# A change to a kernel

A Trainium2 kernel in raw Bass. Each change is traced through the code before it is run; then its result is given, and at the end why.

## The inputs

From the reference program:

~~~python
D_MODEL = 1024
BATCH = 1
SEQ = 256
DEPTH = 2
N_MIXERS = 2
SB_HEADS = 16
SB_HEAD_DIM = D_MODEL // SB_HEADS
Q_BLOCK = 128
D_RNN = (D_MODEL * 5) // 4
LRU_BLOCKS = 10
LRU_BLOCK_W = D_RNN // LRU_BLOCKS
CONV_W = 4
LRU_C = 8.0
D_FF = ((8 * D_MODEL // 3 + 127) // 128) * 128
N_SUB = 3
MACARON_W = 0.5
EPS = 1e-6
N_SB_LAYERS = (DEPTH + 1) // 2
N_LRU_LAYERS = DEPTH // 2
DEPTH_2 = 4
CHUNK = 64
N_MIXERS_2 = 3
MLA_HEADS = 16
QK_NOPE = 64
QK_ROPE = 32
V_HEAD = 64
Q_LORA = 384
KV_LORA = 256
ROPE_THETA = 10000.0
CONV_WIDTH = 31
POOL_WINDOWS = (2, 4, 8, 16)
POOL_GROUPS = len(POOL_WINDOWS)
D_FF_2 = 4 * D_MODEL
NORM_EPS = 1e-6
NEG_INF = -1e30
_first_inputs = second_inputs
_narrow_inputs = second_inputs
_drawn_inputs = setup_inputs
def setup_inputs(seed=0):
    out = dict(first_inputs(seed))
    for name, value in second_inputs(seed + 1).items():
        if name != "x":
            out[name + "_2"] = value
    return out
def setup_inputs(seed=0):
    import zlib
    import numpy as np
    out = dict(_drawn_inputs(seed))
    spreads = {}
    factors = {'lru_b_r': 4.537}
    for name, (base, spread) in spreads.items():
        noise = np.random.default_rng([zlib.crc32(name.encode()), seed]).standard_normal(out[name].shape)
        drawn = base * np.exp(spread * noise) if base else spread * noise
        out[name] = __import__('jax').numpy.asarray(drawn.astype(out[name].dtype))
    for name, factor in factors.items():
        out[name] = (out[name] * factor).astype(out[name].dtype)
    return out
~~~

## The kernel

This version passes the check below. Parts that the changes do not touch are left out, as marked.

~~~python
from contextlib import ExitStack
import numpy as np
import concourse.bass as bass
from concourse import mybir
F32 = mybir.dt.float32
F32R = mybir.dt.float32r
I32 = mybir.dt.int32
ALU = mybir.AluOpType
ACT = mybir.ActivationFunctionType
AX_X = mybir.AxisListType.X
P = 128
D = 1024
S = 256
# ... lines 14 to 16 left out
DR = 1280
NB = DR // P
# ... lines 19 to 46 left out
class Counts:
    def __init__(self):
        self.n = {}
    def get(self, what):
        return self.n.get(what, 0)
    def add(self, what, by):
        self.n[what] = self.get(what) + by
    def next(self, what):
        self.add(what, 1)
        return self.get(what) - 1
# ... lines 57 to 65 left out
def build(nc, t, out, stop=None):
    ctx = ExitStack()
    def sb(name, shape, dt=F32):
        return ctx.enter_context(nc.sbuf_tensor(name, shape, dt))
    def sem(name):
        return ctx.enter_context(nc.semaphore(name))
    with ctx:
# ... lines 73 to 87 left out
        ident = sb("ident", [P, P])
# ... lines 89 to 91 left out
        lsp = sb("lsp", [P, 6, NB])
# ... lines 93 to 142 left out
        def z_banks(m):
            return bk[:, 2 * (m % 3):2 * (m % 3) + 2, 0:384]
# ... lines 145 to 147 left out
        v = place([("lw", [P, 2 * NB, P], F32), ("lg", [P, NB, S], F32), ("lxb", [P, NB, XP], F32),
                   ("lxc", [P, NB, S], F32), ("lri", [P, NB, 2, S], F32)])
        lg, lxb, lxc, lw, lri = (v[n] for n in ("lg", "lxb", "lxc", "lw", "lri"))
        v = place([("more_hi", [P, NB - KD, S], F32R), ("more_lo", [P, NB - KD, S], F32R)])
# ... lines 152 to 160 left out
        v = place([("cu", [P, KD, UP], F32), ("cacc", [P, KD, S], F32), ("stack", [P, KD, 4, XS], F32),
                   ("quads", [P, 2, FOURS, 4, Q], F32), ("wrows", [P, 2, P], F32), ("wcols", [P, FOURS * Q], F32)])
        cu, cacc, stack, quads, wrows, wcols = (
            v[n] for n in ("cu", "cacc", "stack", "quads", "wrows", "wcols"))
# ... lines 165 to 187 left out
        bk = ctx.enter_context(nc.psum_tensor("bk", [P, 8, 512], F32))
# ... lines 189 to 197 left out
        turn_done = sem("turn_done")
        turn_read = sem("turn_read")
# ... lines 200 to 245 left out
        v_ready = sem("v_ready")
# ... lines 247 to 306 left out
        for n, kind in enumerate(kinds):
            groups = list(range(grp, min(grp + GROUPS.get(kind, 0), len(kinds))))
            late = stages[-1]["groups"][-1] if n and stages[-1]["groups"] else None
            stages.append(dict(kind=kind, n=n, c=c, w=w, hid=hid, groups=groups, late=late, nth=kinds[:n].count(kind)))
            c, w, hid, grp = c + CHUNKS[kind], w + WJOBS[kind], hid + PAIRS.get(kind, 0), grp + len(groups)
# ... lines 312 to 343 left out
                return [(lambda o: o[:, 0:2 * QL], lambda r: r[:, h * 2 * QL:(h + 1) * 2 * QL])]
            if c < 2:
                n, wide, at, cw = 2, KVL + ROPE, h * 2 * (KVL + ROPE), KVL + 2 * ROPE
                e = KVL
            else:
                n, wide, at, cw = (2 - h) * 4, NOPE + ROPE, h * 8 * (NOPE + ROPE), P
                e = NOPE
            o3 = lambda o: o[:, 0:n * cw].rearrange("p (a b) -> p a b", b=cw)
            r3 = lambda r: r[:, at:at + n * wide].rearrange("p (a b) -> p a b", b=wide)
            f = ROPE // 2
            return [(lambda o: o3(o)[:, :, 0:wide], lambda r: r3(r)),
                    (lambda o: o3(o)[:, :, wide:wide + f], lambda r: r3(r)[:, :, e + f:e + ROPE]),
                    (lambda o: o3(o)[:, :, wide + f:wide + ROPE], lambda r: r3(r)[:, :, e:e + f])]
        def sq_pair(q):
            return (sig, ev)[q // 2][:, q % 2, :, :]
        def sq_of(j):
            return sq_pair(j // 2)[:, j % 2, :]
        def mod_out(w):
            return bk[:, 4 * (w % 2) + 1, S:S + MODC // P]
        MEAN_CONV = 2 * sum(z["kind"] == "mla" for z in stages[:8]) + 1
        X_END = 4 * len(kinds) + 4
        def lru_t(n):
            return tmp[:, n, :] if n < KD else sig[:, 0, n - KD, :]
        def mod_of(g):
            return (t["mod_w"][g // 3], g % 3 * MODC) if g < 6 else (t["ada_w_2"][(g - 6) // 2], (g - 6) % 2 * MODC)
        def mod_bias(g):
            return col("mod_b", 24 * g, 24) if g < 6 else col("ada_b_2", 24 * (g - 6), 24)
        def is_free(eng, w, i=0):
            eng.wait_ge(bank_free[w % 2], w // 2 + 1 + i)
        def is_read(eng, w, i=0):
            eng.wait_ge(bank_free[w % 2], w // 2 + 2 + i)
        def is_done(eng, c, i=0):
            eng.wait_ge(piece_used, OPS + 2 * c + 8 * i)
        def job_banks(w, n=4, width=S):
            return bk[:, 4 * (w % 2):4 * (w % 2) + n, 0:width]
        def turned_x(w, j):
# ... lines 380 to 385 stand in the diff
            return bk[:, 4 * (w % 2):4 * (w % 2) + 4, :].rearrange("p b n -> p (b n)")[:, 0:n]
        block = ctx.enter_context(nc.Block())
        @block.sync
        def _(sp):
            def chunk(c, src, view, i=0):
                sp.wait_ge(lo_ready, 2 * c + 2 + 8 * i)
                sp.dma_start(view(raw[:, c % RAWS, :]), src).then_inc(landed[c % RAWS], 16)
            def plain(c, w, kt, n, col0, i=0):
                chunk(c, w[kt * P:(kt + n) * P, :][:, bass.ds(col0, 512)].rearrange("(k p) m -> p k m", p=P),
                      lambda r: r[:, 0:n * 512].rearrange("p (k m) -> p k m", m=512), i)
            def some(c, w, kt, n, col0, wide):
                chunk(c, w[kt * P:(kt + n) * P, col0:col0 + wide].rearrange("(k p) m -> p k m", p=P),
                      lambda r: r[:, 0:n * wide].rearrange("p (k m) -> p k m", m=wide))
            def narrow(c, w, col0, i=0):
                chunk(c, w[:, bass.ds(col0, 256)].rearrange("(k p) m -> p k m", p=P),
                      lambda r: r.rearrange("p (k m) -> p k m", m=256), i)
            for name, count in vec[:2]:
                sp.dma_start(rows[ROW[name]:ROW[name] + count, 0, :], vectors[name][:, :]).then_inc(c_loaded, 16)
            for u in range(UNITS):
                if u >= FIRSTS:
                    sp.wait_ge(mod_used, 2 + u - FIRSTS + 1)
                w, at = mod_of(0)
                sp.dma_start(first_mod[:, u % FIRSTS, :], w[u // 2 * P:u // 2 * P + P, at + u % 2 * MODW:at + (u % 2 + 1) * MODW])\
                    .then_inc(first_landed[u % FIRSTS], 16)
            for st in stages:
                c = st["c"]
                if st["kind"] == "ffn1":
                    wg, wd = t["ffn_w_gu"][st["n"] // 3, st["n"] % 3 // 2], t["ffn_w_down"][st["n"] // 3, st["n"] % 3 // 2]
                    with sp.Fori(0, 5) as i:
                        for b in range(4):
                            narrow(c + b, wg, (2 * i + b // 2) * 256 + b % 2 * F1, i)
                    for b in range(2):
                        narrow(c + 20 + b, wg, 10 * 256 + b * F1)
                    for m in range(2):
                        for k in range(6):
                            plain(c + 22 + 6 * m + k, wd, 4 * k, min(4, 22 - 4 * k), 512 * m)
                elif st["kind"] == "sb":
# ... lines 423 to 427 left out
                elif st["kind"] == "lru":
                    for b in range(10):
# ... lines 430 to 439 left out
                        if b == 1:
                            is_done(sp, c)
                            for g, name in enumerate(("lru_w_r", "lru_w_i")):
                                sp.dma_start(lw[:, g * NB:(g + 1) * NB, :], t[name][0].rearrange("n k j -> k n j"))\
# ... lines 444 to 483 left out
        def _(pool):
# ... lines 485 to 526 left out
            pool.memset(ident[:, :], 0.0).then_inc(pool_step, 1)
            pool.wait_ge(pool_step, 1)
            pool.affine_select(out=ident[:, :], in_=ident[:, :], compare_op=ALU.not_equal, fill=1.0, base=0,
# ... lines 530 to 558 left out
            for st in stages:
# ... lines 560 to 590 left out
                elif st["kind"] == "conv":
# ... lines 592 to 595 left out
                    pool.memset(wrows[:, :, :], 0.0).then_inc(wrows_zero, 1)
                    pool.wait_ge(wrows_zero, 2)
                    taps = t["conv_w_dw_2"][0]
                    for f in range(FOURS):
                        n = min(4, WIDTH - 4 * f)
                        pool.dma_start(wrows[Q * (f % 4):Q * (f % 4) + Q, f // 4, 0:Q * n].rearrange("p (i c) -> p i c", c=Q),
# ... lines 602 to 649 left out
                elif st["kind"] == "lru":
                    pool.memset(lxb[:, :, 0:TAPS - 1], 0.0).then_inc(xb_zero, 1)
                    for n in range(NB):
# ... lines 653 to 655 left out
                    for n in range(NB):
# ... lines 657 to 662 left out
        def _(act):
# ... lines 664 to 687 left out
            def partly(i, o, bias=None):
                act.wait_ge(ss_ready, k.get("ss"))
                act.wait_ge(pre_ready, k.get("pre"))
# ... lines 691 to 693 left out
            def tokens_inverse(i, o, bias=None):
                act.wait_ge(ss_ready, k.get("ss"))
                act.wait_ge(pre_ready, k.get("pre"))
# ... lines 697 to 730 left out
            def root(w, scale=1.0):
                inverse_root(job_flat(w, S), scale)
# ... lines 733 to 754 left out
            def y_square(g, w, i):
# ... lines 756 to 760 left out
                if i >= 2:
                    act.wait_ge(ss_ready, k.get("ss"))
# ... lines 763 to 769 left out
            def y_tail(g, w, c):
                act.preload_act_table_set("natural_log_exp_and_others")
                act.wait_ge(t_ready, 4 * g + 2)
                act.wait_ge(ss_ready, k.get("ss"))
# ... lines 774 to 782 left out
            def heads_out(n, bank=4):
                if n >= 0 and n % 2 == 0 and n // 2 < HEADS // 2:
                    act.wait_ge(o_done, k.next("o") + 1)
                    act.activation(a_hi[:, n // 2, :], bk[:, bank + n // 2 % 2, 0:S], ACT.Copy).then_inc(ohi_ready, 1)
            act.dma_start(x[:, :, :], t["x"][0].rearrange("(b p) d -> p b d", p=P)).then_inc(x_landed, 16)
            act.wait_ge(consts, 1)
            act.wait_ge(turn_read, 1)
# ... lines 790 to 796 left out
            act.wait_ge(turn_read, 2)
            act.activation(lsp[:, 0, :], col("lru_lambda", 0, NB), ACT.Abs).then_inc(cact_ready, 1)
# ... lines 799 to 803 left out
            for st in stages:
# ... lines 805 to 815 left out
                if st["kind"] == "ffn2":
                    def relu(w, c, i, e):
                        is_done(act, c + 1 + e, i)
                        act.activation(sig[:, e, :, :], job_banks(w)[:, 2 * e:2 * e + 2, :], ACT.Relu).then_inc(sig_ready, 1)
# ... lines 820 to 835 left out
                elif st["kind"] == "mla":
# ... lines 837 to 842 left out
                    act.activation(sq_pair(0), job_banks(w, 2), ACT.Square).then_inc(sq_ready, 2)
                    pieces(p + 6, p + 8)
                    inverse_root(job_banks(w)[:, 3, :], D / KVL)
# ... lines 846 to 850 left out
                    act.activation(sq_pair(1), job_banks(w + 1, 2), ACT.Square).then_inc(sq_ready, 2)
                    act.activation(sq_pair(2)[:, 0, :], job_banks(w + 1)[:, 2, :], ACT.Square).then_inc(sq_ready, 1)
                    act.activation(cn[:, 0:3, :], job_banks(w + 1, 3), ACT.Copy).then_inc(cq_out, 1)
# ... lines 854 to 856 left out
                    inverse_root(job_banks(w + 1)[:, 3, :], D / QL)
                    for b in range(2):
                        kv_job = w + 2 + 2 * b
                        act.wait_ge(kv_done, 4 * nth + 2 * b + 1)
                        for e in range(2):
                            ins = act.activation(kf[0:NOPE, 8 * b + e:8 * b + 8:2, :],
                                                 job_banks(kv_job)[NOPE * e:NOPE * e + NOPE], ACT.Copy)
# ... lines 864 to 867 left out
                        act.activation(mvt[:, :, 512 * b:512 * b + 512], job_banks(kv_job + 1, 2, 512), ACT.Copy)\
# ... lines 869 to 873 left out
                    for b in range(4):
# ... lines 875 to 877 left out
                        act.activation(qf[0:NOPE, 4 * b:4 * b + 4, :], job_banks(w + 6 + b)[0:NOPE], ACT.Copy)\
# ... lines 879 to 882 left out
                    o0 = k.get("o")
                    m0, zb, ob = HEADS // 2 * nth, 4 * (w % 2), 4 - 4 * (w % 2)
                    for m in range(HEADS // 2 + 4):
                        if m < HEADS // 2:
# ... lines 887 to 889 left out
                            for n in (2 * m, 2 * m + 1):
                                for a in range(2):
                                    s = slice(P * a, P + 2 * P * a)
                                    ins = act.activation(two(mp, m)[:, n % 2, s], bk[:, zb + 2 * (m % 2) + n % 2, s], ACT.Exp,
# ... lines 894 to 898 left out
                        if 2 <= m < HEADS // 2 + 2:
# ... lines 900 to 903 left out
                            act.activation(mpt[:, 2 * (h % 2):2 * (h % 2) + 2, :], bk[:, ob:ob + 2, 0:384], ACT.Copy)\
# ... lines 905 to 910 left out
                elif st["kind"] == "conv":
                    for b in range(4):
                        pieces(p + 4 + 4 * b, p + 8 + 4 * b)
                        is_done(act, c + 1 + 2 * b)
                        for e in range(2):
                            ins = act.activation(sig[:, b % 2, e, :], job_banks(w + b)[:, e, :], ACT.Sigmoid,
# ... lines 917 to 945 left out
                elif st["kind"] == "ffn1":
                    n = st["hid"]
                    def gated(w, slot, pair, i=0):
                        act.activation(sig[:, slot, :, :], job_banks(w, 2), ACT.Silu).then_inc(sig_ready, 1)
# ... lines 950 to 965 left out
                elif st["kind"] == "sb":
                    for b in range(4):
                        pieces(p + 4 + 4 * b, p + 8 + 4 * b)
                        is_done(act, c + 2 + 2 * b)
                        act.activation(qk[:, 4 * b:4 * b + 4, :], job_banks(w + b), ACT.Copy,
                                       scale=DH ** -0.5 if b < 2 else 1.0).then_inc(bank_free[(w + b) % 2], 1)
                        if b == 2:
                            act.wait_ge(later_made, 1)
                            act.activation(ident_r[:, :], ident[:, :], ACT.Copy)
                            act.activation(sb_mr[:, :], sb_m[:, :], ACT.Copy).then_inc(mask_ready, 1)
                    for b in range(2):
                        pieces(p + 20 + 4 * b, p + 24 + 4 * b)
                        is_done(act, c + 10 + 2 * b)
                        act.activation(vt[:, :, 512 * b:512 * b + 512], job_banks(w + 4 + b, 2, 512), ACT.Copy)\
# ... lines 980 to 1001 left out
                elif st["kind"] == "lru":
                    for b in range(5):
                        pieces(p + 4 + 4 * b, p + 8 + 4 * b)
                        is_done(act, c + 2 + 2 * b)
                        banks = job_banks(w + b)
# ... lines 1007 to 1021 left out
                    for n in range(NB):
                        act.wait_ge(ri_done, n + 1)
                        ri = bk[:, (4 * ((w + 3) % 2) + n) % 8, :]
# ... lines 1025 to 1027 left out
                    for n in range(NB):
# ... lines 1029 to 1032 left out
                    for n in range(NB):
                        act.wait_ge(v_ready, n + 1)
# ... lines 1035 to 1040 left out
        def _(pe):
# ... lines 1042 to 1054 left out
            def by_feature(w, act_from=None):
                def go(wh, wl, xh, xl, first, last):
                    if first and act_from is not None:
                        first_feature([(job_banks(w)[:, m, :], wh[:, P * m:P * m + P], wl[:, P * m:P * m + P])
                                       for m in range(4)], act_from)
                        return None
                    for m in range(4):
                        o = job_banks(w)[:, m, :]
# ... lines 1063 to 1068 left out
            def by_token(w):
                def go(wh, wl, xh, xl, first, last):
                    for b in range(2):
                        o = job_banks(w, 2, 512)[:, b, :]
# ... lines 1073 to 1078 left out
            def job(c, w, i, xs, kt0, kts, ready, outs=None, tail=None):
                is_free(pe, w, i)
# ... lines 1081 to 1099 left out
            def keep_busy(bank, n):
                for _ in range(n):
                    pe.matmul(bank[:, 0:P], one1[:, :], one1[:, :], start=True, stop=True)
            def turn_x(w):
                n = 5 * k.next("passages")
                for b in range(2):
                    for j in range(KD):
# ... lines 1107 to 1110 left out
                        ins = pe.transpose(turned_x(w, j)[:, P * b:P * b + P], xt[:, b, P * j:P * j + P], ident[:, :])
# ... lines 1112 to 1121 left out
            def first_gate_up(c, w, act_from, early):
                if not early:
                    gate_up(c, w, 0, act_from=act_from)
                    return
                is_free(pe, w)
                for q in range(2):
                    p = 2 * c + q
                    pe.wait_ge(lo_ready, 2 * RAWS + p + 3)
                    for r in range(4):
                        f = 4 * q + r
                        if f == 0:
                            first_feature([(job_banks(w)[:, m, :], *(z[:, (p + m // 2 * 2) % OPS, P * (m % 2):P * (m % 2) + P]
# ... lines 1134 to 1136 left out
                        for m in range(4):
                            o, s = job_banks(w)[:, m, :], 256 * r + P * (m % 2)
# ... lines 1139 to 1143 left out
            def gate_up(c, w, i, second=None, act_from=None):
                is_free(pe, w, i)
                for q in range(4):
                    p = 2 * c + q
                    pe.wait_ge(lo_ready, 2 * RAWS + p + 1 + 8 * i)
                    for r in range(4):
                        f = q % 2 * 4 + r
                        if act_from is not None and q == 0 and f == 0:
                            first_feature([(job_banks(w)[:, m, :], *(z[:, p % OPS, P * m:P * m + P] for z in (w_hi, w_lo)))
                                           for m in range(2)], act_from)
                            continue
                        if act_from is not None and q < 2:
                            pe.wait_ge(act_ready, act_from + f + 1)
                        for m in range(2):
                            o = job_banks(w)[:, q // 2 * 2 + m, :]
                            wh, wl = (z[:, p % OPS, 256 * r + P * m:256 * r + P * m + P] for z in (w_hi, w_lo))
                            pe.matmul(o, wh, a_hi[:, f, :], start=(f == 0), stop=False)
                            pe.matmul(o, wh, a_lo[:, f, :], start=False, stop=False)
                            ins = pe.matmul(o, wl, a_hi[:, f, :], start=False, stop=(f == KD - 1))
                    ins.then_inc(piece_used, 1)
                    if second is not None and q == 1:
                        second()
            def mean(w, src, n, ready=None):
                is_free(pe, w)
                for j in range(n):
# ... lines 1169 to 1172 left out
                    ins = pe.matmul(job_flat(w, S), ones[:, :], src(j), start=(j == 0), stop=(j == n - 1))
# ... lines 1174 to 1177 left out
            def heads_of(m, v, wts, ready, bank=4):
                pe.wait_ge(*ready)
                if m >= 2:
                    pe.wait_ge(oact_ready, k.get("oact") + m - 1)
                for a in range(2):
                    for e in range(2):
                        o, h = bk[DH * e:DH * e + DH, bank + m % 2, :], 2 * m + e
# ... lines 1185 to 1192 left out
            def turn(w, blocks):
                is_free(pe, w)
                for j, b in enumerate(blocks):
                    r = b.shape[0]
                    ins = pe.transpose(job_flat(w, 2048)[:, P * j:P * j + r], b, ident[0:r, 0:r])
                ins.then_inc(turn_done, 1)
                k.add("turn", 1)
            def mod_sum(g, w):
                is_free(pe, w)
# ... lines 1202 to 1206 left out
                k.add("turn", 1)
            def turned():
                pe.wait_ge(turn_read, k.get("turn"))
# ... lines 1210 to 1212 left out
            turn(0, [rows[0:2 * KD, 0, :]])
            turned()
            pe.wait_ge(loaded, 16 * NLOADS)
            turn(0, [rows[0:min(P, NROW - P * j), j, :] for j in range(1, NPT)])
            turned()
            pe.wait_ge(pos_ready, 1)
            pe.wait_ge(consts, 4)
            for j in range(2):
                pe.matmul(bk[:, 0, j:j + 1], rrow[:, j, :], one1[0:1, 0:1], start=True, stop=True)
            pe.matmul(bk[:, 2, 0:S], one1[0:1, :], pos_f[:, :], start=True, stop=True).then_inc(rope_in, 1)
            turn_x(0)
            mod_sum(0, 0)
            turned()
            pe.wait_ge(rope_read, 1)
            for st in stages:
# ... lines 1228 to 1232 left out
                elif g:
                    is_free(pe, w)
                    keep_busy(job_banks(w)[:, 3, :], 16 if after(g) == "post" else 6)
                if g:
                    turn_x(w)
                turned()
                nq = act_base[g]
                act_in = lambda f: (act_ready, nq + f + 1)
                first_in = lambda f: act_in(f) if f else (ahi_ready, KD * k.get("ahi") + 1)
                if st["kind"] == "ffn2":
                    first_gate_up(c, w, nq, early(g))
                    turned()
                    gate_up(c + 2, w + 1, 0)
                    with pe.Fori(1, 4) as i:
                        for b in range(2):
                            gate_up(c + 2 * b, w + b, i)
                    job(c + 16, w + 8, 0, H, 0, F2 // P, lambda f: (hid_ready, 2 + st["hid"] + f // 2 + 1), by_token(w + 8))
                    job(c + 24, w + 9, 0, H, 0, F2 // P, None, by_token(w + 9), tail=True)
                elif st["kind"] == "mla":
                    C = (lambda f: cn_hi[:, f, :], lambda f: cn_lo[:, f, :])
                    nc_ = 3 * st["nth"]
                    def by_columns(w, starts):
                        def go(p, r, f, xs, first, last):
                            wh, wl = (z[:, p % OPS, :] for z in (w_hi, w_lo))
                            xh, xl = (z(f) for z in xs)
                            for m, a in enumerate(starts(r)):
                                o = job_banks(w)[:, m, :]
# ... lines 1260 to 1270 left out
                    for n, (width, starts) in enumerate(((KVL + 2 * ROPE, (0, P, KVL - NOPE)), (QL, (0, P, 2 * P)))):
                        is_free(pe, w + n)
                        go = by_columns(w + n, lambda r: [r * width + a for a in starts])
                        for q in range(4):
                            p = 2 * (c + 2 * n) + q
                            pe.wait_ge(lo_ready, 2 * RAWS + p + 1)
                            for r in range(2):
                                if n == 0 and q + r == 0:
                                    first_feature([(job_banks(w)[:, m, :], w_hi[:, p % OPS, a:a + P], w_lo[:, p % OPS, a:a + P])
# ... lines 1280 to 1285 left out
                            if n and q == 0:
                                c_mean(job_banks(w)[:, 3, :], [sq_pair(0)[:, j, :] for j in range(2)])
                        turned()
                    pe.wait_ge(cn_ready, nc_ + 1)
                    for b in range(2):
                        p = 2 * (c + 4 + b)
                        j = w + 2 + 2 * b
                        is_free(pe, j)
                        for r in range(2):
# ... lines 1295 to 1297 left out
                            for m in range(4):
                                o, s = job_banks(j)[:, m, :], slice(P * m, P * m + P)
# ... lines 1300 to 1303 left out
                        is_free(pe, j + 1)
                        if b == 0:
                            c_mean(job_banks(w + 1)[:, 3, :], [sq_pair(1 + j // 2)[:, j % 2, :] for j in range(3)])
                        for a in range(2):
                            for r in range(2):
                                wh, wl = (z[:, (p + r) % OPS, 512:] for z in (w_hi, w_lo))
                                xh, xl = (z(3 + r)[:, P * a:P * a + P] for z in C)
                                o = job_banks(j + 1, 2, 512)[:, a, :]
# ... lines 1312 to 1317 left out
                    for b in range(4):
                        is_free(pe, w + 6 + b)
# ... lines 1320 to 1326 left out
                                ins = go(p, r, 2 * q + r, C, q == 0 and r == 0, q == 1)
                            ins.then_inc(piece_used, 1)
                    is_read(pe, w + 8)
                    pe.wait_ge(kr_ready, nth + 1)
                    m0, zb, ob = HEADS // 2 * nth, 4 * (w % 2), 4 - 4 * (w % 2)
                    def later_keys(z):
                        return z.rearrange("p (b q) -> p b q", q=P // 2)[:, 1:6:4, :]
                    for m in range(HEADS // 2 + 4):
                        if m < HEADS // 2:
                            pe.wait_ge(qf_ready, 4 * nth + m // 2 + 1)
                            if m >= 2:
                                pe.wait_ge(p_ready, m0 + m - 1)
                            for e in range(2):
                                n, o = 2 * m + e, bk[:, zb + 2 * (m % 2) + e, 0:384]
                                pe.matmul(o[:, 0:P], qf[:, n, 0:P], kf[:, n, 0:P], start=True, stop=True)
                                pe.matmul(o[:, P:384], qf[:, n, P:S], kf[:, n, :], start=False, stop=True, skip_group_check=True)
                                ins = pe.matmul(later_keys(o), unseen_r[:, 0:P], later_keys(unseen_r[:, P:512]), start=False, stop=True,
                                                skip_group_check=True)
                            ins.then_inc(s_done, 1)
                        if 2 <= m < HEADS // 2 + 2:
                            h = m - 2
                            if h == 0:
                                is_read(pe, w + 9)
                            pe.wait_ge(pn_ready, m0 + h + 1)
                            if h >= 1:
                                pe.wait_ge(pt_ready, m0 + h)
                            for e in range(2):
                                for a in range(3):
                                    ins = pe.transpose(bk[:, ob + e, P * a:P * a + P],
                                                       two(mp, h)[:, e, P * a:P * a + P], ident[:, :])
                            ins.then_inc(pt_done, 1)
                        if m >= 4:
                            h = m - 4
                            heads_of(h, mvt, [mpt[:, 2 * (h % 2) + e, :] for e in range(2)], (pt_ready, m0 + h + 1), ob + 2)
                    pe.wait_ge(oact_ready, k.get("oact"))
                    job(c + 10, w + 10, 0, A, 0, KD, None, by_token(w + 10))
# ... lines 1363 to 1377 stand in the diff
                    def part_mean(js, last=False):
                        for j in js:
                            pe.wait_ge(conv_act, j + 1)
                            ins = pe.matmul(job_flat(w + 5, S), ones[:, :], cacc[:, j, :], start=(j == 0),
                                            stop=(last and j == js[-1]))
                        if last:
                            ins.then_inc(mean_done, 1)
                    is_free(pe, w + 4)
                    for n in range(KD):
                        if n == 4:
                            is_free(pe, w + 5)
                        if n == KD - 1:
                            part_mean(range(4))
                        if n % 2 == 0:
                            pe.wait_ge(stacked[n // 2], 16 * 16)
                        pe.wait_ge(quads_made, n + 1)
                        for f in range(FOURS):
                            for j in range(4):
                                ins = pe.matmul(conv_out(w, n)[Q * j:Q * j + Q, :], quads[:, n % 2, f, j, :],
                                                stack[:, n, j, 4 * f:4 * f + S], start=(f == 0), stop=(f == FOURS - 1))
# ... lines 1398 to 1403 stand in the diff
                    pe.wait_ge(lo_ready, 2 * RAWS + 2 * c + 2)
                    for q in range(4):
                        if q % 2 == 0:
                            is_free(pe, w + q // 2)
                        pe.wait_ge(act_ready, nq + 2 * q + 2)
                        for b in range(2):
                            o, s = y_bank(w + q // 2, b, 256 * q, 256 * q + 256), slice(P * b, P * b + P)
                            for r in range(2):
                                wh, wl = (z[:, (2 * c + r) % OPS, 256 * q:256 * q + 256] for z in (w_hi, w_lo))
                                xh, xl = a_hi[:, 2 * q + r, s], a_lo[:, 2 * q + r, s]
                                pe.matmul(o, xh, wh, start=(r == 0), stop=False)
                                pe.matmul(o, xh, wl, start=False, stop=False)
                                ins = pe.matmul(o, xl, wh, start=False, stop=(r == 1))
                            ins.then_inc(pool_done, 1)
                    pe.wait_ge(pool_done, KD)
                    pe.sem_inc(piece_used, 2)
                elif st["kind"] == "ffn1":
                    first_gate_up(c, w, nq, early(g))
                    turned()
                    gate_up(c + 2, w + 1, 0)
                    with pe.Fori(1, 4) as i:
                        for b in range(2):
                            gate_up(c + 2 * b, w + b, i)
                    for b in range(8, 11):
                        gate_up(c + 2 * b, w + b, 0, second=(lambda: mod_sum(st["groups"][0], w + 10)) if b == 9 else None)
                        turned()
                    job(c + 22, w + 11, 0, H, 0, 22, lambda f: (hid_ready, 2 + st["hid"] + f // 2 + 1), by_token(w + 11))
                    job(c + 28, w + 12, 0, H, 0, 22, None, by_token(w + 12), tail=True)
                elif st["kind"] == "sb":
                    for i in range(2):
                        for b in range(2):
                            job(c + 2 * b, w + b, i, A, 0, KD, first_in if i + b == 0 else None,
                                by_feature(w, nq) if i + b == 0 else None)
                            turned()
                    for b in range(2):
                        job(c + 8 + 2 * b, w + 4 + b, 0, A, 0, KD, None, by_token(w + 4 + b))
# ... lines 1440 to 1450 left out
                                pe.matmul(z_banks(m)[:, e, 0:S], qk[r, KD + m, 0:P], qk[r, m, :], start=True, stop=True)
                            for e, r in enumerate(rows_of):
                                pe.matmul(z_banks(m)[:, e, S:384], qk[r, KD + m, P:S], qk[r, m, P:S], start=False, stop=True,
                                          skip_group_check=True)
                            for e in range(2):
                                o = z_banks(m)[:, e, :]
                                ins = pe.matmul(own_keys(o), ident_r[:, :], own_keys(sb_mr[:, :]), start=False, stop=True,
                                                skip_group_check=True)
                            ins.then_inc(z_done, 1)
                        if 1 <= m <= HEADS // 2:
                            pe.wait_ge(sp_ready, m)
                            for e in range(2):
                                o, s = z_banks(m - 1)[:, e, :], two(sb_s, m - 1)[:, e, :]
                                pe.matmul(o[:, 0:S], tri[:, :], s[:, 0:S], start=False, stop=True, skip_group_check=True)
                                pe.matmul(o[:, P:S], mone[:, :], s[:, S:384], start=False, stop=True, skip_group_check=True)
                                ins = pe.matmul(o[:, S:384], tri[:, :], s[:, S:384], start=False, stop=True,
                                                skip_group_check=True)
                            ins.then_inc(suf_done, 1)
                        if m >= 2:
                            heads_of(m - 2, vt, [two(sb_w, m - 2)[:, e, :] for e in range(2)], (e_ready, m - 1), 6)
                    pe.wait_ge(oact_ready, HEADS // 2)
                    job(c + 12, w + 6, 0, A, 0, KD, None, by_token(w + 6))
                    job(c + 14, w + 7, 0, A, 0, KD, None, by_token(w + 7), tail=True)
                elif st["kind"] == "lru":
                    for b in range(5):
                        job(c + 2 * b, w + b, 0, A, 0, KD, first_in if b == 0 else None, by_feature(w, nq) if b == 0 else None)
                        turned()
                    is_read(pe, w + 3)
                    pe.wait_ge(lw_landed, 32)
                    for n in range(NB):
                        if n == 4:
                            is_read(pe, w + 4)
                        pe.wait_ge(xc_ready, n + 1)
                        if n >= 8:
                            pe.wait_ge(ri_ready, n - 7)
                        ri = bk[:, (4 * ((w + 3) % 2) + n) % 8, :]
                        pe.matmul(ri[:, 0:S], lw[:, n, :], lxc[:, n, :], start=True, stop=True)
# ... lines 1488 to 1493 stand in the diff
        def _(dve):
            k = Counts()
            dve.sem_inc(lo_ready, 2 * RAWS)
            dve.sem_inc(mod_used, 2)
            dve.sem_inc(hid_ready, 2)
            def own(ins):
                ins.then_inc(dve_step, 1)
                return k.next("step") + 1
            def own_wait(n):
                dve.wait_ge(dve_step, n)
            def pieces(a, b, i=0):
                for p in range(a, b):
                    c = p // 2
                    if p >= NPIECE or p - 1 in double:
                        continue
                    dve.wait_ge(hi_ready, p + 1 + 8 * i)
                    for o, r in split(p):
                        ins = dve.tensor_tensor(o(w_lo[:, p % OPS, :]), r(raw[:, c % RAWS, :]),
                                                o(w_hi[:, p % OPS, :].bitcast(F32)), ALU.subtract)
                    ins.then_inc(lo_ready, 2 if p in double else 1)
            def mod_add(g, r, h):
                cc = cact[:, 0:KD] if g < 6 else cact[:, KD:2 * KD]
                if g == 0:
                    u = 2 * r + h
                    src = first_mod[:, u % FIRSTS, :]
                    dve.wait_ge(first_landed[u % FIRSTS], 16 * (u // FIRSTS + 1))
                else:
                    src = mod_raw[:, h, :]
                    dve.wait_ge(mod_landed[h], 16 * (UNITS // 2 * (g - 1) + r + 1))
                dve.wait_ge(mod_used, UNITS * g + 2 * r + h + 1)
                a = mod_acc[:, h * MODW:(h + 1) * MODW]
                if g and isinstance(r, int) and r == 0:
                    dve.wait_ge(mod_folded, 2 * g - 1 + h)
                if isinstance(r, int) and r == 0:
                    dve.tensor_scalar(a, src, cc[:, 0:1], None, ALU.mult).then_inc(mod_used, 1)
                    return
                dve.scalar_tensor_tensor(out=a, in0=src, scalar=cc[:, bass.ds(r, 1)],
# ... lines 1531 to 1536 left out
            def turn_in(dst, w, n):
                dve.wait_ge(turn_done, k.next("turn") + 1)
                dve.tensor_copy(dst, job_flat(w, n)).then_inc(turn_read, 1)
            def mod_finish(g, w):
                dve.wait_ge(turn_done, k.next("turn") + 1)
                dve.tensor_tensor(mv[:, g, :], mod_out(w), mod_bias(g), ALU.add).then_inc(turn_read, 1)
                dve.wait_ge(turn_read, k.get("turn"))
# ... lines 1544 to 1554 left out
            def inverse():
                s = k.get("rms") % 2
# ... lines 1557 to 1645 left out
            def heads_out(n, bank=4):
                if n >= 0 and n % 2 == 0 and n // 2 < HEADS // 2:
                    m = n // 2
                    dve.wait_ge(ohi_ready, k.next("ohi") + 1)
                    dve.tensor_tensor(a_lo[:, m, :], bk[:, bank + m % 2, 0:S], a_hi[:, m, :].bitcast(F32),
                                      ALU.subtract).then_inc(oact_ready, 1)
            dve.wait_ge(consts, 1)
            for j in range(4):
                s = slice(32 * j, 32 * j + 32)
                ins = dve.tensor_copy(stripes[s, :], ident[s, s])
# ... lines 1656 to 1669 left out
            def decay_ends():
                r, s = lsp[:, 2, :], lsp[:, 0, :]
                own_wait(own(dve.scalar_tensor_tensor(out=s, in0=s, scalar=2.0, in1=r, op0=ALU.mult, op1=ALU.mult)))
                own_wait(own(dve.tensor_scalar(r, col("lru_lambda", 0, NB), -1.0, 0.0, ALU.mult, ALU.max)))
# ... lines 1674 to 1676 left out
            def angles():
                dve.wait_ge(rope_in, 1)
                own_wait(own(dve.tensor_copy(rcol[:, :], bk[:, 0, 0:2])))
                ang, tr, red = rs[:, 0, :], rs[:, 1, :], rs[:, 2, :]
                dve.tensor_scalar(ang, bk[:, 2, 0:S], rcol[:, 0:1], None, ALU.mult).then_inc(rope_read, 1)
# ... lines 1682 to 1716 left out
            for st in stages:
# ... lines 1718 to 1751 left out
                elif st["kind"] == "mla":
# ... lines 1753 to 1758 left out
                    def c_norm(name, first, count, src, last=None):
# ... lines 1760 to 1766 left out
                        if last is not None:
                            dve.wait_ge(c_normed, k.get("cn") + 1)
# ... lines 1769 to 1778 left out
                    dve.tensor_tensor(a, job_banks(w)[R, 2, :], rope[R, :], ALU.mult)
                    own_wait(own(dve.tensor_tensor(b_, job_banks(w)[S_, 2, :], rope[S_, :], ALU.mult)))
# ... lines 1781 to 1783 left out
                    c_norm("mla_kv_norm_g_2", 3, 2, lambda j: job_banks(w)[:, j, :], (bank_free[w % 2], 1))
# ... lines 1785 to 1798 left out
                    def queries(b):
                        dve.wait_ge(nope_out, 4 * nth + b + 1)
                        dve.tensor_tensor(qf[NOPE:P, 4 * b:4 * b + 4, :], job_banks(w + 6 + b)[NOPE:P],
# ... lines 1802 to 1810 left out
                    for m in range(HEADS // 2 + 5):
                        if m < HEADS // 2:
                            dve.wait_ge(s_done, m0 + m + 1)
                            for a in range(2):
                                ins = dve.tensor_reduce(top[:, 2 * m:2 * m + 2, a:a + 1],
                                                        bk[:, zb + 2 * (m % 2):zb + 2 * (m % 2) + 2, P * a:P + 2 * P * a],
# ... lines 1817 to 1822 left out
                        heads_out(2 * (m - 5), ob + 2)
                        if 1 <= m <= HEADS // 2:
                            h = m - 1
                            dve.wait_ge(p_ready, m0 + h + 1)
                            own_wait(own(dve.reciprocal(part[:, 2 * h:2 * h + 2, :], total[:, 2 * h:2 * h + 2, :])))
                            for e in range(2):
                                for a in range(2):
                                    s = two(mp, h)[:, e, P * a:P + 2 * P * a]
                                    ins = dve.tensor_scalar(s, s, part[:, 2 * h + e, a:a + 1], None, ALU.mult)
                            ins.then_inc(pn_ready, 1)
                            if m <= 2:
                                pieces(p + 21 + m, p + 22 + m)
                            if m in (2, 3, 5, 6):
                                unit(6 + (2, 3, 5, 6).index(m))
                    for j in range(3):
                        unit(10 + j)
                        pieces(p + 24 + j, p + 25 + j)
                    first_half(g, w + 10, c + 12)
                    unit(13)
                    pieces(p + 27, p + 28)
                    unit(14)
                    pieces(p + 28, p + 29)
                    unit(15)
                    pieces(p + 29, p + 31)
                    second_half(g, w + 11, c + 14)
                    post(g)
                elif st["kind"] == "conv":
                    dve.wait_ge(cu_zero, 1)
                    def quad(n):
                        if n >= 2:
                            dve.wait_ge(dw_done, n - 1)
                        taps = wcols[:, :].rearrange("p (f t) -> p f t", t=Q)[:, :, 4 * n:4 * n + 4]
                        dve.tensor_tensor(quads[:, n % 2, :, :, :], taps.unsqueeze(3).to_broadcast([P, FOURS, 4, Q]),
                                          stripes[:, :].unsqueeze(1).unsqueeze(1).to_broadcast([P, FOURS, 4, Q]), ALU.mult)\
                            .then_inc(quads_made, 1)
                    for b in range(4):
                        for h in range(4):
# ... lines 1860 to 1867 stand in the diff
                        is_done(dve, c + 2 + 2 * b)
                        dve.wait_ge(csig_ready, b + 1)
                        for e in range(2):
                            ins = dve.scalar_tensor_tensor(
                                out=cu[:, 2 * b + e, WIDTH - 1:], in0=job_banks(w + b)[:, 2 + e, :],
                                scalar=col("conv_b_pw1_2", 2 * b + e),
                                in1=sig[:, b % 2, e, :], op0=ALU.add, op1=ALU.mult)
                        ins.then_inc(cu_ready, 1)
                        dve.wait_ge(cu_ready, b + 1)
                        dve.sem_inc(bank_free[(w + b) % 2], 1)
                    for n in range(2, KD):
                        quad(n)
                    dve.wait_ge(mean_done, MEAN_CONV)
                    for q in range(4):
                        dve.tensor_tensor(tmp[:, 2 * q:2 * q + 2, :], cacc[:, 2 * q:2 * q + 2, :],
                                          job_flat(w + 5, S).unsqueeze(1).to_broadcast([P, 2, S]), ALU.subtract)\
                            .then_inc(xc2_ready, 1)
                    iv = inverse()
                    dve.wait_ge(xc2_ready, 4)
                    for j in range(KD + 2):
                        if j < KD:
                            dve.scalar_tensor_tensor(out=tmp[:, j, :], in0=tmp[:, j, :], scalar=col("conv_ln_g_2", j), in1=iv,
                                                     op0=ALU.mult, op1=ALU.mult).then_inc(ln_ready, 1)
                        if j >= 2:
                            dve.wait_ge(ln_hi, j - 1)
                            dve.tensor_tensor(a_lo[:, j - 2, :], tmp[:, j - 2, :], a_hi[:, j - 2, :].bitcast(F32),
                                              ALU.subtract).then_inc(act_ready, 1)
                    pieces(p + 20, p + 23)
                    dve.wait_ge(row_in, 32)
                    first_half(g, w + 5, c + 10)
                    pieces(p + 23, p + 27)
                    second_half(g, w + 6, c + 12)
                    post(g)
                elif st["kind"] == "pool":
                    dve.wait_ge(h_ready, k.get("h") + KD)
                    src, dst = ph, pa
                    step = None
# ... lines 1905 to 1926 left out
                elif st["kind"] == "ffn1":
                    def product(w, c, slot, n, i=0):
# ... lines 1929 to 1931 left out
                        dve.tensor_tensor(ev[:, slot, :, :], sig[:, slot, :, :], job_banks(w)[:, 2:4, :], ALU.mult)\
# ... lines 1933 to 1992 left out
                elif st["kind"] == "lru":
# ... lines 1994 to 2013 left out
                    for n in range(NB):
                        dve.wait_ge(a_ready, n + 1)
                        step[n] = own(dve.tensor_tensor(lri[:, n, 0, :], lxb[:, n, 0:S], lxb[:, n, 0:S], ALU.mult))
                    for n in range(NB):
                        own_wait(step[n])
                        dve.scalar_tensor_tensor(out=lri[:, n, 0, :], in0=lri[:, n, 0, :], scalar=1.0,
                                                 in1=lru_t(n), op0=ALU.add, op1=ALU.mult).then_inc(v_ready, 1)
                    for i in range(NB + 3):
                        n = i
                        if n < NB:
# ... lines 2024 to 2027 left out
                        if 0 <= n < NB:
# ... lines 2029 to 2032 left out
                        if 0 <= n < NB:
# ... lines 2034 to 2036 left out
                        if 0 <= n < NB:
# ... lines 2038 to 2062 left out
~~~

## The check

Each version is built for the chip and then run in the instruction-level simulator with its race detector on. The run must end, and the outputs must be finite and agree with the reference within bounds. A version can fail by a data race, a semaphore race, a deadlock, NaN or inf, wrong values, a read of memory that it has not written, or a refusal by the build. The simulator fills memory that was never written with NaN and refuses most reads of bytes that still belong to an earlier tile.

## Change 1, to the kernel above

~~~diff
--- before.py
+++ after.py
@@ -380,6 +380,8 @@
             return bk[:, 4 * ((w + 1) % 2) + j // 2, S * (j % 2):S * (j % 2) + S]
         def conv_out(w, n):
             return bk[:, 4 * (w % 2) + n % 7 if n % 7 < 4 else 4 * ((w + 1) % 2) + n - 3, 0:S]
+        def taps_turned(w):
+            return bk[:, 4 * (w % 2) + 3, 0:2 * P]
         def y_bank(w, b, a, e):
             return bk[:, 4 * (w % 2) + b, a % 512:a % 512 + e - a]
         def job_flat(w, n):
@@ -1363,15 +1365,13 @@
                     job(c + 12, w + 11, 0, A, 0, KD, None, by_token(w + 11), tail=True)
                 elif st["kind"] == "conv":
                     first_gate_up(c, w, nq, early(g))
-                    turned()
                     is_free(pe, w + 1)
                     pe.wait_ge(wrows_landed, 16 * FOURS)
                     for h in range(2):
-                        ins = pe.transpose(job_flat(w + 1, 2 * P)[:, P * h:P * h + P], wrows[:, h, :], ident[:, :])
+                        ins = pe.transpose(taps_turned(w + 1)[:, P * h:P * h + P], wrows[:, h, :], ident[:, :])
                     ins.then_inc(turn_done, 1)
                     k.add("turn", 1)
-                    turned()
-                    gate_up(c + 2, w + 1, 0)
+                    gate_up(c + 2, w + 1, 0, second=turned)
                     with pe.Fori(1, 2) as i:
                         for b in range(2):
                             gate_up(c + 2 * b, w + b, i)
@@ -1398,6 +1398,7 @@
                         ins.then_inc(dw_done, 1)
                     part_mean(range(4, KD), last=True)
                     y_mean(w + 6)
+                    keep_busy(job_banks(w + 5)[:, 3, :], 16)
                     job(c + 8, w + 5, 0, A, 0, KD, lambda f: (act_ready, nq + KD + f + 1), by_token(w + 5))
                     job(c + 10, w + 6, 0, A, 0, KD, None, by_token(w + 6), tail=True)
                 elif st["kind"] == "pool":
@@ -1488,6 +1489,9 @@
                         pe.matmul(ri[:, S:2 * S], lw[:, NB + n, :], lxc[:, n, :], start=True, stop=True)\
                             .then_inc(ri_done, 1)
                     pe.wait_ge(ri_ready, NB)
+                    is_free(pe, w + 5)
+                    pe.wait_ge(v_ready, NB)
+                    keep_busy(job_banks(w + 5)[:, 3, :], 24)
                     job(c + 10, w + 5, 0, A, 0, NB, lambda f: (lact_ready, f + 1), by_token(w + 5))
                     job(c + 13, w + 6, 0, A, 0, NB, None, by_token(w + 6), tail=True)
         @block.vector
@@ -1860,8 +1864,9 @@
                             pieces(p + 4 + 4 * b + h, p + 5 + 4 * b + h)
                         if b == 0:
                             dve.wait_ge(turn_done, k.next("turn") + 1)
-                            dve.tensor_copy(wcols[:, :], job_flat(w + 1, 2 * P)).then_inc(turn_read, 1)
-                        if b == 3:
+                            dve.tensor_copy(wcols[:, :], taps_turned(w + 1)).then_inc(turn_read, 1)
+                        if b == 2:
+                            dve.wait_ge(turn_read, k.get("turn"))
                             dve.wait_ge(stripes_made, 1)
                             quad(0)
                             quad(1)
~~~

### Trace

1. The hunks, in order.
- H1: new `taps_turned(w)` = `bk[:, 4*(w%2)+3, 0:256]`, the fourth bank of job w's group.
- H2 (PE, conv): drops the `turned()` after `first_gate_up`; the two tap transposes write `taps_turned(w+1)` instead of `job_flat(w+1, 256)` (first bank of the group); the `turned()` after them becomes `second=turned` inside `gate_up(c+2, w+1, 0)`. Touches `turn_done`, `turn_read`.
- H3 (PE, conv): `keep_busy(job_banks(w+5)[:, 3, :], 16)` after `y_mean(w+6)`.
- H4 (PE, lru): `is_free(pe, w+5)`, a wait on `v_ready >= NB`, then 24 matmuls into bank 3 of group w+5.
- H5 (DVE, conv): the `wcols` copy reads `taps_turned(w+1)`; `quad(0)`, `quad(1)` move from b == 3 to b == 2, behind a new wait on `turn_read`.

2. H1, shape. `taps_turned` is [128, 256] fp32, 1024 bytes of a 2 KiB bank. Each transpose writes [128, 128] fp32 from `wrows[:, h, :]` (SBUF, fp32). DVE reads one PSUM input into `wcols` [P, FOURS*Q], the same 256 columns the old line copied. All operands are legal.

3. H2, does `gate_up(c+2, w+1, 0)` overwrite the taps before DVE copies them? It writes `job_banks(w)[:, q//2*2 + m, :]`. With w even, group w+1 is banks 4..7 and the taps sit in bank 7.
- q=0, q=1: banks 4, 5.
- after q=1: `second()`, that is `pe.wait_ge(turn_read, k.get("turn"))`, with the count already raised by `k.add("turn", 1)`.
- q=2, q=3: banks 6, 7.
The copy carries `.then_inc(turn_read, 1)`, so bank 7 is written only after it completes. During the copy PE writes banks 4 and 5, different banks from 7.

4. H2, who last used bank 7 before the transposes? `is_free(pe, w+1)` precedes them and covers the group's previous job. `turn_x(w)` also writes there: `turned_x(w, j)` gives bank `4*((w+1)%2) + j//2`, so j=6,7 land in bank 7, columns 0..255 and 256..511. The old target, bank 4, held j=0,1. The readers of `turned_x` are left out. In `first_gate_up` with `early` false, `gate_up(..., act_from=nq)` waits `act_ready >= nq+f+1` up to f=7 at q=1; if activation f is formed from `turned_x(w, f)`, bank 7 is read out by then. The early path has its wait lines left out (1134 to 1136), but its matmuls consume all eight features f = 4q+r. The passing ffn path writes banks 6, 7 of w+1 after `first_gate_up`, `turned()`, `is_free` and the `lo_ready` waits of `gate_up` itself; the printed lines show no reader that stays open here.

5. H2, the removed first `turned()`. It waited `turn_read >= k.get("turn")`. The stage head already has `turned()` after `turn_x(w)`. The printed `turn_x` lines show only `k.next("passages")`; lines 1112 to 1121 are left out. If `turn` does not grow between the two calls, the second wait repeats a value already met. `mod_sum` adds a turn, and its output `mod_out(w)` is bank 1 of a group, columns 256 up; no `mod_sum` call is printed between the stage head and this line. If a turn were outstanding, `turn_done` would be raised twice before DVE's first wait, yet both increments come from PE in order, and bank 1 columns 0..255 would be written at q=0. No printed line creates such a turn.

6. H2, can the late `turned()` deadlock? PE needs, before it, pieces 2(c+2) and 2(c+2)+1 = p+4, p+5 through `lo_ready`. DVE at b=0 runs `pieces(p+4 .. p+7)` and then waits `turn_done`. `turn_done` is raised before `gate_up`, so the copy does not depend on that `gate_up`. Pieces p+4..p+7 were produced before the copy in the old code too, when PE had not yet used any of them; their slots therefore need no `piece_used` beyond `first_gate_up`. The cycle does not close.

7. H3, `keep_busy` in conv. It writes columns 0..127 of bank 3 in group (w+5)%2 = (w+1)%2, bank 7 for even w. Who else uses that bank? `conv_out(w, n)`: n=0..3 give banks 0..3; n=4,5,6 give `4 + n - 3` = 5, 6, 7; n=7 gives 7%7=0, bank 0. So `conv_out(w, 6)` is in bank 7. The reader is ACT, writing `cacc`, signalled by `conv_act`. `part_mean(range(4, KD), last=True)` runs `pe.wait_ge(conv_act, j+1)` for j=4..7 before the matmul that reads `cacc[:, j, :]`; at j=6 the wait is 7. The increment line is left out, but `cacc[:, 6]` is complete at that value, and it is the evacuation of bank 7. `keep_busy` follows these waits on PE.

8. H3, neighbours. The mean is in `job_flat(w+5, S)`, bank 4, which DVE reads after `mean_done`; a different bank. `y_mean(w+6)` is left out; its argument names group w%2, banks 0..3. The following `job(..., by_token(w+5))` writes `job_banks(w, 2, 512)`, banks 4 and 5. `start=True` clears written-bits of bank 7 only, as the Trainium skill page "PSUM — Partial Sum Buffer" states for the bank holding the output; no open accumulation lives there. The next writer of bank 7 is PE itself, and the page "TensorE: Matmul & The Clock Gate" of the Trainium skill states that matmuls start and end in program order. `one1[:, :]` is the operand the existing `keep_busy` call uses: [128,128] against an output of 128 columns.

9. H4, banks. `ri` for n is bank `(4*((w+3)%2) + n) % 8`. With w even: n=0→4, 3→7, 4→0, 7→3, 8→4, 9→5. Group w+5 has the parity of w+3, so `keep_busy` writes bank 7, the `ri` of n=3. `pe.wait_ge(ri_ready, NB)` = 10 precedes it, the same semaphore that guards reuse at n>=8 (`ri_ready >= n-7`). All reads of bank 7 are done.

10. H4, waits. `is_free(pe, w+5)` is the wait that `job` opens with on the next line, so it adds no new dependence. `v_ready` gets one increment per n in the DVE loop, 10 in all, matching NB = 1280/128 = 10; ACT's `v_ready >= n+1` shows a single lru stage counting from zero. Those increments need `a_ready` and `lru_t(n)`, downstream of `ri`, and the job's `lact_ready` inputs come after `v_ready`. One engine increments, so the value 10 has one meaning. Piece work between lines 1994 and 2013 is left out; it cannot need job w+5, whose inputs follow `v_ready`.

11. H5, `wcols`. Written at b=0 by DVE, read by `quad` at b=2; the new `dve.wait_ge(turn_read, k.get("turn"))` has the count raised by `k.next("turn")` at b=0, so it is met by the copy itself and orders the read. `quad(0)`, `quad(1)` wait on no `dw_done`.

12. H5, does `quads` overlap something alive at b=2? It is placed in the same `place` list as `cu`, `cacc`, `stack`, `wrows`, `wcols`, so disjoint from them. Overlap with earlier stages' views is already passed: DVE writes `cu` and `wcols` of this list at b=0. Weight pieces use `w_hi`, `w_lo`, `raw`, whose allocation is left out. PE reads `quads` only after `quads_made >= n+1`; the count order 1, 2, then `quad(2..7)` is unchanged. `stripes` was written by DVE at the start, behind `stripes_made`.

13. Weighing. No printed line leads to a fault. The riskiest new access is the transpose into bank 7 without the first `turned()`, which rests on the `act_ready` waits inside `first_gate_up` and `is_free(pe, w+1)`; its reuse is closed by `second=turned` at q == 1. A race there through unseen readers of `turned_x` remains the main doubt. The forecast is a pass.

Verdict before the run: it passes the check (chance of passing: 69 in 100).

### Result

The version passed the check. It also gave the right result on a Trainium2 chip.

## Why change 1 passed

A near version failed with a data race:

~~~text
PsumBankConflict: PSUM bank conflict (core 0): PE WRITE(bk) and the earlier DVE READ(bk) both use PSUM bank 3, partitions 0-31, and nothing orders them: the earlier instruction is DVE instruction #1227 and engine PE is only synchronized with DVE instructions through #1225.
Prior Instruction I-20626 : DVE TensorCopy wait:S[turn_done]>=15 out=[dt.float32@wcols_78_set:[[256, 128], [1, 256]]] in=[dt.float32@bk_set+1792:[[4096, 128], [1, 256]]]  update:S[turn_read]++1
[cut]
~~~

From that version to this one:

~~~diff
--- before.py
+++ after.py
@@ -382,5 +382,5 @@
             return bk[:, 4 * (w % 2) + n % 7 if n % 7 < 4 else 4 * ((w + 1) % 2) + n - 3, 0:S]
         def taps_turned(w):
-            return bk[:, 4 * (w % 2) + 3, S:S + 2 * P]
+            return bk[:, 4 * (w % 2) + 3, 0:2 * P]
         def y_bank(w, b, a, e):
             return bk[:, 4 * (w % 2) + b, a % 512:a % 512 + e - a]
@@ -1372,6 +1372,5 @@
                     ins.then_inc(turn_done, 1)
                     k.add("turn", 1)
-                    gate_up(c + 2, w + 1, 0)
-                    turned()
+                    gate_up(c + 2, w + 1, 0, second=turned)
                     with pe.Fori(1, 2) as i:
                         for b in range(2):
~~~

The riskiest place is the bank that holds the turned taps. `taps_turned(w + 1)` is the fourth bank of job w+1's group, and `gate_up(c + 2, w + 1, 0, ...)` writes `job_banks(w)[:, q // 2 * 2 + m, :]`. That is the first two banks at q=0,1 and the last two at q=2,3. `second=turned` runs after q == 1 and waits on `turn_read`, which DVE's `wcols` copy raises on completion. PE therefore enters the taps' bank only after the copy.

The near version put the taps at `S:S + 2 * P`, beside `gate_up`'s columns 0..255, and called `turned()` after the whole `gate_up`. The message names that copy: offset 1792 = 3×512 + 256, bank 3, column 256. The PE write is likely the q=2, m=1 matmul.

The rule comes from the Trainium skill page "PSUM — Partial Sum Buffer". Two engines on one bank × quadrant at once collide even at disjoint columns: status 1004, with reads mostly wrong. The message agrees, counting by bank and partitions.

In the passing kernel, `turned()` stood before `gate_up`. The column change only puts the taps where `gate_up` writes; the wait closes the race. The old columns with the new wait: not run.

The trace in hindsight. Step 3 decided it: `second()` at q == 1 waits on `turn_read` before the taps' bank is written. Bank numbers assumed w even; the message puts the taps in bank 3, so w is odd in the conv stage, and the argument holds with the groups swapped. Steps 4 and 5 rested on the unseen readers of `turned_x` and the tail of `turn_x`. Step 7 rested on the unseen `conv_act` increment, step 8 on a guess at `y_mean`'s banks, steps 6 and 10 on unseen piece waits. The race-detector pass settles these doubts for the simulator, including the dropped first `turned()`.

To carry over. When a PE wait for a PSUM copy moves later so that matmuls overlap the copy, list the banks each matmul writes before the wait and confirm none is the bank being read. Disjoint columns of one bank do not separate two engines.
